# A change to a kernel

A Trainium2 kernel in raw Bass. Each change is traced through the code before it is run; then its result is given, and at the end why.

## The inputs

From the reference program:

~~~python
D_MODEL = 1024
BATCH = 1
SEQ = 512
DEPTH = 2
DEC_BATCH = 8
DEC_SEQ = 1
PAST_LEN = 2048
PAGE_SIZE = 128
N_A_LAYERS = DEPTH // 2
N_B_LAYERS = DEPTH - N_A_LAYERS
H_A = 4
DK_A = D_MODEL // 2 // H_A
DV_A = D_MODEL // H_A
QK_A = H_A * DK_A
VW_A = H_A * DV_A
GATE_RANK = 16
GATE_TAU = 16.0
GLA_CHUNK = 32
IN_A = 2 * QK_A + 2 * VW_A + GATE_RANK
H_B = 8
DH_B = D_MODEL // (2 * H_B)
DV_B = 2 * DH_B
KW_B = H_B * 2 * DH_B
VW_B = H_B * DV_B
Q_BLOCK = 128
N_EXPERTS = 16
N_GROUPS = 4
EXPERTS_PER_GROUP = N_EXPERTS // N_GROUPS
TOP_K = 2
D_FF_EXPERT = D_MODEL // 2
DEEPNORM_ALPHA = (2.0 * DEPTH) ** 0.25
DEEPNORM_BETA = (8.0 * DEPTH) ** -0.25
LN_EPS = 1e-5
RMS_EPS = 1e-6
NEG_BIG = -1e30
kernel_name = 'yoco_gla_diffattn_grouped_moe_step'
~~~

The reference program's inputs, by name, type and shape:

~~~text
x_prompt: float32 [1, 512, 1024]
x_sample: float32 [8, 1, 1024]
c_prompt: float32 [1, 1024]
c_sample: float32 [8, 1024]
state_gla: float32 [1, 8, 4, 128, 256]
cache_k: float32 [160, 128, 8, 128]
cache_v: float32 [160, 128, 8, 128]
page_table: int32 [8, 16]
w_ada: float32 [2, 1024, 6144]
b_ada: float32 [2, 6144]
ln_mix_g: float32 [2, 1024]
ln_mix_b: float32 [2, 1024]
ln_ffn_g: float32 [2, 1024]
ln_ffn_b: float32 [2, 1024]
w_in_a: float32 [1, 1024, 3088]
w_gate_up_a: float32 [1, 16, 512]
b_gate_a: float32 [1, 512]
gn_a: float32 [1, 256]
w_o_a: float32 [1, 1024, 1024]
w_ada_kv: float32 [1024, 2048]
b_ada_kv: float32 [2048]
w_kv: float32 [1024, 2048]
w_q_b: float32 [1, 1024, 1024]
lam_q1: float32 [1, 64]
lam_k1: float32 [1, 64]
lam_q2: float32 [1, 64]
lam_k2: float32 [1, 64]
subln_b: float32 [1, 128]
w_o_b: float32 [1, 1024, 1024]
w_router: float32 [1024, 16]
b_router: float32 [16]
w_exp_gate: float32 [2, 16, 1024, 512]
w_exp_up: float32 [2, 16, 1024, 512]
w_exp_down: float32 [2, 16, 512, 1024]
~~~

## The kernel

This version passes the check below. Parts that the changes do not touch are left out, as marked.

~~~python
import math
from contextlib import ExitStack, nullcontext
import numpy as np
import concourse.bass as bass
from concourse import mybir
F32 = mybir.dt.float32
I32 = mybir.dt.int32
ALU = mybir.AluOpType
ACT = mybir.ActivationFunctionType
AX = mybir.AxisListType
P = 128
D = 1024
KT = D // P
SEQ, NS = 512, 8
TOK = SEQ + NS
TILES = [(i, P) for i in range(SEQ // P)] + [(SEQ // P, NS)]
NTT = len(TILES)
PAST, PAGE = 2048, 128
PAGES = PAST // PAGE
HA, DKA, DVA, CH = 4, 128, 256, 32
# ... lines 21 to 27 left out
SLOT_TILES = (2 * TOK + NE * (P - 1)) // P
# ... lines 29 to 47 left out
def allocate(nc, ctx):
    m = Mem()
    def sb(name, shape, dt=F32):
        return ctx.enter_context(nc.sbuf_tensor(name, shape, dt))
    m.x = sb("x_res", [P, NTT, D])
    m.xt = sb("xt", [P, KT, SEQ + 32])
    m.M = sb("arena_m", [P, 8 * D])
    m.mod = m.M[:, 0:6 * D].rearrange("p (s v n) -> p s v n", v=3, n=D)
    m.lnr = view(m.M, 6 * D, 2, D)
    m.ident = sb("ident", [P, P])
    m.ones = sb("ones", [P, P])
    m.fold = sb("fold", [P, 32])
# ... lines 60 to 68 left out
    m.ct = view(m.small, 224, KT, 32)
    m.W = sb("arena_w", [P, 24576])
    m.R = sb("arena_r", [P, 9984])
    m.ps = [ctx.enter_context(nc.psum_tensor(f"ps{i}", [P, 512], F32)) for i in range(8)]
    m.psd = lambda n: m.ps[n]
    m.modD = nc.dram_tensor("mod_rows", (NVEC, NS + 1, D), F32).ap()
    m.xmD = nc.dram_tensor("xm_rows", (TOK, D), F32).ap()
# ... lines 76 to 80 left out
def view(t, off, *shape):
    n = int(np.prod(shape))
    v = t[:, off:off + n]
    if len(shape) == 2:
        return v.rearrange("p (a b) -> p a b", b=shape[1])
    if len(shape) == 3:
        return v.rearrange("p (a b c) -> p a b c", b=shape[1], c=shape[2])
    return v
def wait(eng, sem, value):
    if not isinstance(value, int) or value > 0:
        eng.wait_ge(sem, value)
def first_chunks(nc, ctx, m, name, src):
    m.wr = [view(m.W, u * 4096, KT, 512) for u in range(2)]
    return [(m.wr[c], src.rearrange("(p k) n -> p k n", k=KT)[:, :, c * 512:(c + 1) * 512],
             ctx.enter_context(m_semaphore(nc, f"{name}_w_in{c}"))) for c in range(2)]
def stage_constants(nc, ctx, m):
    s_z = ctx.enter_context(m_semaphore(nc, "const_filled"))
    s_id = ctx.enter_context(m_semaphore(nc, "ident_ok"))
    with nc.Block() as block:
        @block.gpsimd
        def _(g):
# ... lines 102 to 104 left out
            nc.gpsimd.memset(m.xt[:, :, TOK:SEQ + 32], 0.0)
# ... lines 106 to 109 left out
        def _(v):
            v.wait_ge(s_id, 1)
            nc.vector.tensor_reduce(out=m.fold[:, :], in_=m.ident[:, :].rearrange("p (g r) -> p r g", r=32), axis=AX.X, op=ALU.add)
def sample_parts(nc, m, bank, lhs, w):
    for k in range(KT):
        g = k % 4
        last = nc.tensor.matmul(bank[32 * g:32 * g + 32, :], lhs[:, k, :], w[:, k, :], start=(k < 4), stop=(k >= 4),
                                tile_position=(0, 32 * g))
    return last
def sample_sum(nc, m, bank, shares):
    return nc.tensor.matmul(bank[0:32, :], m.fold[:, :], shares, start=True, stop=True)
class Ada:
    COLS = 4 * 512
    STEPS = KT // 2
    def __init__(self, nc, ctx, m, a, name, groups, bufs, bias, rows, banks):
        sem = lambda n: ctx.enter_context(m_semaphore(nc, f"{name}_ada_{n}"))
        self.nc, self.m, self.groups = nc, m, groups
        self.bufs = [view(b, 0, 2, self.COLS) for b in bufs]
        self.bias, self.rows, self.banks = bias, rows, banks
        self.w_in = [sem(f"w_in{u}") for u in range(len(bufs))]
        self.b_in, self.used, self.mm, self.ev = (sem(n) for n in ("b_in", "used", "mm", "ev"))
# ... lines 131 to 137 left out
    def load(self, sp, s):
        n, q, u = s // self.STEPS, s % self.STEPS, s % len(self.bufs)
        if q == 0:
            wait(sp, self.mm, n)
            sp.dma_start(self.bias, self.src[n][1].unsqueeze(0)).then_inc(self.b_in, 16)
        wait(sp, self.used, s - len(self.bufs) + 1)
        sp.dma_start(self.bufs[u], self.src[n][0][:, 2 * q:2 * q + 2, :]).then_inc(self.w_in[u], 16)
    def product(self, pe, s):
        n, q, u = s // self.STEPS, s % self.STEPS, s % len(self.bufs)
        bank = self.banks[n % len(self.banks)]
        pe.wait_ge(self.w_in[u], 16 * (s // len(self.bufs) + 1))
        if q == 0:
            wait(pe, self.ev, n - len(self.banks) + 1)
            pe.wait_ge(self.b_in, 16 * n + 16)
            for g in range(4):
                self.nc.tensor.matmul(bank[32 * g:32 * g + 32, :], self.m.ones[0:1, 0:32], self.bias[:, 512 * g:512 * g + 512],
                                      start=True, stop=False, tile_position=(0, 32 * g))
        for k in range(2):
            for g in range(4):
                last = self.nc.tensor.matmul(bank[32 * g:32 * g + 32, :], self.m.ct[:, 2 * q + k, :],
                                             self.bufs[u][:, k, 512 * g:512 * g + 512], start=False,
                                             stop=(q == self.STEPS - 1 and k == 1), tile_position=(0, 32 * g))
        last.then_inc(self.used, 1)
        if q == self.STEPS - 1:
            pe.wait_ge(self.used, s + 1)
            pe.nop().then_inc(self.mm, 1)
    def evacuate(self, eng, copy, n):
# ... lines 165 to 167 left out
        copy(self.rows[u], self.banks[n % len(self.banks)][:, :]).then_inc(self.ev, 1)
    def store(self, eng, n):
        eng.wait_ge(self.ev, n + 1)
# ... lines 171 to 176 left out
def stage_ada(nc, ctx, m, a, load_x, ahead):
    sem = lambda n: ctx.enter_context(m_semaphore(nc, n))
# ... lines 179 to 182 left out
    ada = Ada(nc, ctx, m, a, "mix0", [0], [m.W[:, (2 + u) * 4096:(3 + u) * 4096] for u in range(4)], m.R[0:1, D:3 * D],
              [m.R[:, 3 * D:3 * D + 512]], [m.ps[1]])
    rows = ada.rows[0]
    NV = 2 * (NS + 1)
    vec_ps = m.ps[0][:, 0:KT * NV].rearrange("p (k n) -> p k n", n=NV)
    vec = view(m.R, 4 * D, KT, NV)
    half = Ada.STEPS // 2
    with nc.Block() as block:
        @block.sync
        def _(sp):
            sp.dma_start(crow[0:NS, :], a["c_sample"]).then_inc(c_in, 16)
            sp.dma_start(m.R[NS:NS + 1, 0:D], a["c_prompt"]).then_inc(c_in, 16)
            for q in range(half):
                ada.load(sp, q)
            sp.dma_start(m.x[:, 0:NTT - 1, :], load_x[0].rearrange("b (i p) n -> p (b i) n", p=P)).then_inc(x_in, 16)
            sp.dma_start(m.x[0:NS, NTT - 1, :], load_x[1].rearrange("b s n -> (b s) n")).then_inc(x_in, 16)
            for q in range(half, Ada.STEPS):
                ada.load(sp, q)
# ... lines 201 to 203 left out
        def _(pe):
# ... lines 205 to 211 left out
            for q in range(half):
                ada.product(pe, q)
# ... lines 214 to 221 left out
            for q in range(half, Ada.STEPS):
                ada.product(pe, q)
            pe.wait_ge(ada.ev, 1)
            columns = rows.rearrange("p (j k) -> p k j", k=KT)
            picks = m.ident[:, :].rearrange("p (v h r) -> p h v r", v=2, h=2)
            for k in range(KT):
                for h in range(2):
                    last = nc.tensor.matmul(vec_ps[64 * h:64 * h + 64, k, :].rearrange("p (v b) -> p v b", v=2), columns[:, k, :],
                                            picks[:, h, :, 0:NS + 1], start=True, stop=True, tile_position=(0, 64 * h))
            last.then_inc(vec_mm, 1)
        def x_copy(eng, copy, done, i, r, c):
            eng.wait_ge(x_tr, i + 1)
            copy(m.xt[:, 4 * c:4 * c + 4, i * P:i * P + r],
                 m.ps[2 + 2 * (i % 3) + c][:, :].rearrange("p (k t) -> p k t", t=P)[:, :, 0:r]).then_inc(done, 1)
        shift = lambda k: vec[:, k, NS:NS + 1]
        scale = lambda k: vec[:, k, NV - 1:NV]
        @block.vector
        def _(v):
            nc.vector.memset(m.ct, 0.0).then_inc(zeroed, 1)
            v.wait_ge(zeroed, 1)
            v.wait_ge(ct_ps, 1)
            nc.vector.tensor_copy(m.ct[:, :, 0:NS + 1], m.ps[0][:, 0:16 * KT].rearrange("p (k c) -> p k c", c=16)[:, :, 0:NS + 1]).then_inc(ct_ok, 1)
            for i, r in TILES:
                x_copy(v, nc.vector.tensor_copy, x_cp1, i, r, 1)
            v.wait_ge(vec_mm, 1)
            nc.vector.tensor_copy(vec[:, :, 0:NS + 1], vec_ps[:, :, 0:NS + 1])
            nc.vector.tensor_scalar(vec[:, :, NS + 1:NV], vec_ps[:, :, NS + 1:NV], 1.0, None, ALU.add).then_inc(vec_ok, 1)
            v.drain()
            v.wait_ge(x_cp0, NTT)
            v.wait_ge(x_cp1, NTT)
            for k in range(3, KT):
                nc.vector.tensor_scalar(m.xt[:, k, 0:SEQ], m.xt[:, k, 0:SEQ], scale(k), shift(k), ALU.mult, ALU.add)
            own = m.xt[:, :, SEQ:TOK]
            nc.vector.tensor_tensor(own, own, vec[:, :, NS + 1:NV - 1], ALU.mult)
            v.drain()
            nc.vector.tensor_tensor(own, own, vec[:, :, 0:NS], ALU.add)
        @block.scalar
        def _(s):
            for i, r in TILES:
                x_copy(s, nc.scalar.copy, x_cp0, i, r, 0)
            ada.evacuate(s, nc.scalar.copy, 0)
            s.wait_ge(vec_ok, 1)
            s.wait_ge(x_cp0, NTT)
            s.wait_ge(x_cp1, NTT)
            for k in range(3):
                nc.scalar.activation(m.xt[:, k, 0:SEQ], m.xt[:, k, 0:SEQ], ACT.Identity, scale=scale(k), bias=shift(k))
def modulation_rows(sp, m, vec, v0, v1, done):
    sp.dma_start(m.mod[0:NS, 1, v0:v1, :], m.modD[vec + v0:vec + v1, 0:NS, :].rearrange("v b n -> b v n")).then_inc(done, 16)
    sp.dma_start(m.mod[:, 0, v0:v1, :], m.modD[vec + v0:vec + v1, NS, :].partition_broadcast(P)).then_inc(done, 16)
def stage_gla_project(nc, ctx, m, a, ahead):
    sem = lambda n: ctx.enter_context(m_semaphore(nc, f"glap_{n}"))
    w_in = [loaded for _, _, loaded in ahead]
# ... lines 274 to 279 stand in the diff
    m.v = view(m.W, 8192, NTT, D)
    m.r = view(m.W, 13312, NTT, D)
    m.q = view(m.W, 18432, HA, TOK)
    m.k = view(m.W, 18432 + HA * TOK, HA, TOK)
# ... lines 284 to 292 stand in the diff
              [m.R[:, 6656 + 512 * u:7168 + 512 * u] for u in range(2)], [m.ps[6], m.ps[7], m.ps[2], m.ps[3]])
    with nc.Block() as block:
        @block.sync
        def _(sp):
            ada_next = {2: range(0, 5), 3: range(5, 9), 4: range(9, 13), 5: range(13, 16)}
            for c in range(1, 6):
                if c >= 2:
                    for step in ada_next[c]:
                        ada.load(sp, step)
                    if c - 2 < 2:
                        sp.wait_ge(qk_mm, HA * (c - 1))
                    else:
# ... lines 305 to 312 stand in the diff
        def _(pe):
            def own_parts(c):
                wait(pe, s_ev, c)
                sample_parts(nc, m, m.ps[4], m.xt[:, :, SEQ:SEQ + 32], m.wr[c]).then_inc(s_mm, 1)
            def own_sum(c):
                pe.wait_ge(s_sh, c + 1)
                sample_sum(nc, m, m.ps[5], shares).then_inc(s_sum, 1)
            def own_columns(c):
                pe.wait_ge(s_row, c + 1)
                for h in range(HA):
                    last = nc.tensor.transpose(m.ps[4][:, h * NS:(h + 1) * NS], own_rows[0:NS, h * P:(h + 1) * P], m.ident[0:NS, 0:NS])
                last.then_inc(s_tr, 1)
            for c in range(2):
                pe.wait_ge(w_in[c], 16)
                for h in range(HA):
                    n = c * HA + h
                    if n >= 2:
                        pe.wait_ge(qk_ev, n - 1)
                    for k in range(KT):
                        w = m.wr[c][:, k, h * P:(h + 1) * P]
                        last = nc.tensor.matmul(m.ps[n % 2][:, :], w, m.xt[:, k, 0:SEQ], start=(k == 0), stop=(k == KT - 1))
                    if h == HA - 1:
                        own_parts(c)
                        pe.wait_ge(s_mm, c + 1)
                        last = pe.nop()
                    last.then_inc(qk_mm, 1)
                    ada.product(pe, n)
                    if n == HA:
# ... lines 341 to 379 stand in the diff
        @block.scalar
        def _(s):
            for n in range(2 * HA):
                s.wait_ge(qk_mm, n + 1)
                dst = (m.q, m.k)[n // HA]
                scale = DKA ** -0.5 if n < HA else 1.0
                nc.scalar.activation(dst[:, n % HA, 0:SEQ], m.ps[n % 2][:, :], ACT.Copy, scale=scale).then_inc(qk_ev, 1)
# ... lines 387 to 393 stand in the diff
            s.wait_ge(ex, 1)
            nc.scalar.activation(t1, t1, ACT.Ln, bias=1.0).then_inc(ln, 1)
            for c in range(4):
                s.wait_ge(sh_mm, c + 1)
                wait(s, sm_mm, c)
                nc.scalar.copy(shares, m.ps[0][:, :]).then_inc(sh_cp, 1)
                for i in range(NTT - 1):
                    if c >= 2:
                        n = c * (NTT - 1) + i
                        s.wait_ge(vr_mm, n + 1)
                        nc.scalar.activation(m.r[:, i, (c - 2) * 512:(c - 1) * 512], m.ps[4 + n % 4][:, :], ACT.Silu).then_inc(r_ev, 1)
                s.wait_ge(sm_mm, c + 1)
                if c == 1:
                    nc.scalar.copy(m.v[32:32 + NS, NTT - 1, 512:1024], m.ps[1][0:NS, :])
                nc.scalar.activation((m.v, m.r)[c // 2][0:NS, NTT - 1, (c % 2) * 512:(c % 2 + 1) * 512], m.ps[1][0:NS, :],
                                     (ACT.Copy, ACT.Silu)[c // 2]).then_inc(sm_ev, 1)
                if 1 <= c <= 2:
                    ada.store(s, 1 + c)
            ada.finish(s)
        @block.vector
        def _(v):
            def own_shares(c):
                v.wait_ge(s_mm, c + 1)
                nc.vector.tensor_copy(shares, m.ps[4][:, :]).then_inc(s_sh, 1)
            def own_row(c):
                v.wait_ge(s_sum, c + 1)
                nc.vector.tensor_copy(own_rows, m.ps[5][0:32, :]).then_inc(s_row, 1)
            def own_done(c):
# ... lines 422 to 427 stand in the diff
            own_done(0)
# ... lines 429 to 442 stand in the diff
                    v.wait_ge(vr_mm, n + 1)
                    nc.vector.tensor_copy(m.v[:, i, c * 512:(c + 1) * 512], m.ps[4 + n % 4][:, :]).then_inc(v_ev, 1)
                if c == 1:
                    ada.evacuate(v, nc.vector.tensor_copy, 2)
                    v.wait_ge(ln, 1)
                    nc.vector.tensor_scalar(m.g, m.g, 0.0, None, ALU.min)
                    v.drain()
                    nc.vector.tensor_tensor(m.g, m.g, t1, ALU.subtract)
                    v.drain()
                    nc.vector.tensor_scalar(m.g, m.g, 1.0 / TAU, None, ALU.mult)
                    ada.evacuate(v, nc.vector.tensor_copy, 3)
def stage_gla_prompt(nc, ctx, m, a):
    sem = lambda n: ctx.enter_context(m_semaphore(nc, f"gla_{n}"))
    fill_ok, tab_ok, zero_ok = sem("fill_ok"), sem("tab_ok"), sem("zero_ok")
    dif_ok, exp_ok, fac_ok, kl_tr, kl_ok, at_mm, at_ok, ds_mm, s_ok, o_mm, o_ev, s_out = (
        sem(n) for n in ("dif_ok", "exp_ok", "fac_ok", "kl_tr", "kl_ok", "at_mm", "at_ok", "ds_mm", "s_ok", "o_mm",
                         "o_ev", "s_out"))
    y_fill = sem("y_fill")
    NSUB = P // CH
    NTL = SEQ // P
    off = [HA * TOK]
    def take(*shape):
        v = view(m.R, off[0], *shape)
        off[0] += int(np.prod(shape))
        return v
    cum, dmid, d1, d2, dlast = ([take(HA, P) for _ in range(2)] for _ in range(5))
    kls, ats = ([take(HA, P) for _ in range(2)] for _ in range(2))
    reset = take(HA, P)
    tri = take(1, P)[:, 0, :]
    S = [view(m.W, u * D, HA, DVA) for u in range(2)]
    QM, KM, L1, L2, QE, KL = ([view(m.W, 2 * D + (6 * u + j) * 512, HA, P) for u in range(2)] for j in range(6))
    eend = [m.small[:, 480 + 4 * u:484 + 4 * u] for u in range(2)]
    kl_ps = [m.ps[u][:, :].rearrange("p (h k) -> p h k", k=P) for u in range(2)]
    at_ps = [m.ps[2 + u][:, :].rearrange("p (h t) -> p h t", t=P) for u in range(2)]
    subs = lambda t: t.rearrange("p h (c t) -> p h c t", t=CH)
    halves = lambda t: t.rearrange("p h (c t) -> p h c t", t=P // 2)
    def odd_even(t):
        pairs = t.rearrange("p h (a b t) -> p h a b t", b=2, t=CH)
        return pairs[:, :, :, 0, :], pairs[:, :, :, 1, :]
    with nc.Block() as block:
        @block.gpsimd
        def _(g):
            nc.gpsimd.memset(reset, 1.0).then_inc(fill_ok, 1)
            nc.gpsimd.memset(tri, 1.0).then_inc(fill_ok, 1)
            g.wait_ge(fill_ok, 2)
# ... lines 488 to 491 left out
        def _(v):
            V = nc.vector
            def differences(i):
# ... lines 495 to 497 left out
                V.tensor_tensor_scan(cum[u].rearrange("p h t -> p (h t)"), reset.rearrange("p h t -> p (h t)"),
                                     m.gp[:, i, :, :].rearrange("p h t -> p (h t)"), 0.0, ALU.mult, ALU.add)
                v.drain()
                c4 = subs(cum[u])
                mid = c4[:, :, :, CH // 2 - 1:CH // 2].to_broadcast([P, HA, NSUB, CH])
# ... lines 503 to 505 left out
                edge = even[:, :, :, CH - 1:CH].to_broadcast([P, HA, NSUB // 2, CH])
# ... lines 507 to 509 left out
                middle = c2[:, :, 0, P // 2 - 1:P // 2].to_broadcast([P, HA, P // 2])
                V.tensor_tensor(e2[:, :, 0, :], middle, c2[:, :, 0, :], ALU.subtract)
                V.tensor_tensor(e2[:, :, 1, :], c2[:, :, 1, :], middle, ALU.subtract)
                V.tensor_tensor(dlast[u], cum[u][:, :, P - 1:P].to_broadcast([P, HA, P]), cum[u], ALU.subtract).then_inc(dif_ok, 1)
            def products(i):
                u, tok = i % 2, slice(i * P, (i + 1) * P)
# ... lines 516 to 527 left out
            def scores(i):
                v.wait_ge(at_mm, i + 1)
                wait(v, o_mm, i - 1)
                V.tensor_tensor(ats[i % 2], at_ps[i % 2], tri.unsqueeze(1).to_broadcast([P, HA, P]), ALU.mult).then_inc(at_ok, 1)
# ... lines 532 to 598 left out
        def _(pe):
            def factors(i):
# ... lines 601 to 607 left out
                for h in range(HA):
                    for c in range(NSUB):
                        r = slice(c * CH, (c + 1) * CH)
                        nc.tensor.matmul(at_ps[u][r, h, r], KM[u][:, h, r], QM[u][:, h, r], start=True, stop=True,
                                         tile_position=(0, c * CH))
                    for c in range(0, NSUB, 2):
                        s_, t_ = slice(c * CH, (c + 1) * CH), slice((c + 1) * CH, (c + 2) * CH)
                        nc.tensor.matmul(at_ps[u][s_, h, t_], L1[u][:, h, s_], L1[u][:, h, t_], start=True, stop=True,
                                         tile_position=(0, c * CH))
                for h in range(HA):
                    last = nc.tensor.matmul(at_ps[u][0:P // 2, h, P // 2:P], L2[u][:, h, 0:P // 2], L2[u][:, h, P // 2:P],
                                            start=True, stop=True, tile_position=(0, 0))
# ... lines 620 to 646 left out
        def _(sp):
            most = 2 * MIN_PAIRS * P
            sp.dma_start(m.yD[most:SLOTS, :].rearrange("(t p) n -> p t n", p=P),
                         m.lnr[:, 0:1, :].to_broadcast([P, (SLOTS - most) // P, D])).then_inc(y_fill, 16)
# ... lines 651 to 654 left out
def stage_gla_sample(nc, ctx, m, a):
    sem = lambda n: ctx.enter_context(m_semaphore(nc, f"glas_{n}"))
# ... lines 657 to 659 left out
    st = view(m.W, 0, NS * HA, DVA)
    off = HA * TOK
    eg = view(m.R, off, HA, NS)
    qsel = view(m.R, off + 32, HA, NS * NS)
# ... lines 664 to 666 left out
    with nc.Block() as block:
        @block.sync
        def _(sp):
            for n in range(NS // 2):
                c = slice(2 * n * HA, 2 * (n + 1) * HA)
# ... lines 672 to 686 left out
        def _(s):
            nc.scalar.activation(eg, m.gs, ACT.Exp).then_inc(eg_ok, 1)
        @block.vector
        def _(v):
            nc.vector.memset(qsel, 0.0)
            v.drain()
            nc.vector.tensor_copy(qsel[:, :, 0:NS * NS:NS + 1], m.q[:, :, SEQ:TOK]).then_inc(qs_ok, 1)
# ... lines 694 to 709 left out
        def _(pe):
            pe.wait_ge(dg_ok, 2)
            pe.wait_ge(qs_ok, 1)
            def spread(b):
                if b >= 2:
                    pe.wait_ge(s_ok, b - 1)
                for n in range(2):
                    nc.tensor.matmul(m.ps[2 * (b % 2) + n][:, :], sel[n][:, b * P:(b + 1) * P],
                                     m.v[32 * n:32 * n + NS, NTT - 1, n * 512:(n + 1) * 512], start=True, stop=True,
                                     tile_position=(32 * n, 0)).then_inc(vb_mm, 1)
            spread(0)
            for b in range(NS):
# ... lines 722 to 724 left out
                for h in range(HA):
                    last = nc.tensor.matmul(m.ps[4 + h][32 * h:32 * h + NS, 0:DVA], qsel[:, h, b * NS:(b + 1) * NS],
                                            st[:, b * HA + h, :], start=(b == 0), stop=(b == NS - 1),
                                            tile_position=(0, 32 * h))
            last.then_inc(o_mm, 1)
def stage_mix_output(nc, ctx, m, name, groups, gain, gate_r, factor, w_o, ln_rows, gate_vec, next_vec, router, w_at=0):
    sem = lambda n: ctx.enter_context(m_semaphore(nc, f"{name}_{n}"))
    gn_in, w_in, eps_ok, sq_ok, sd_ok, row_ok, tr, cp, mm, ev, sh_mm, sh_cp = (sem(n) for n in
        ("gn_in", "w_in", "eps_ok", "sq_ok", "sd_ok", "row_ok", "tr", "cp", "mm", "ev", "sh_mm", "sh_cp"))
# ... lines 734 to 741 left out
    w = view(m.W, w_at, KT, D)
    order = [TILES[-1]] + TILES[:-1]
    ln = LayerNorm(nc, ctx, m, name)
    with nc.Block() as block:
# ... lines 746 to 765 left out
        def _(s):
            def transposed(s, n):
                i, r = order[n % NTT]
                s.wait_ge(tr, n + 1)
                for c in range(2):
                    last = nc.scalar.copy(m.xt[:, 4 * c:4 * c + 4, i * P:i * P + r],
# ... lines 772 to 794 left out
        def _(v):
# ... lines 796 to 832 left out
            for n, (i, r) in enumerate(order):
# ... lines 834 to 838 left out
                nc.vector.tensor_tensor(row, row, gn[0:r, :].unsqueeze(1).to_broadcast([r, groups, width]), ALU.mult)
                v.drain()
                last = nc.vector.tensor_tensor(row, row, ss[0:r, i, :].unsqueeze(2).to_broadcast([r, groups, width]), ALU.mult)
# ... lines 842 to 849 left out
            for n, (i, r) in enumerate(order):
                v.wait_ge(mm, n + 1)
                banks = (6, 7) if n == 0 else (4, 5) if n % 2 else (6, 7)
                ln.mixed(v, i, r, [m.ps[b] for b in banks]).then_inc(ev, 1)
# ... lines 854 to 856 left out
        def _(pe):
# ... lines 858 to 874 left out
            def project(n):
                i, r = order[n]
                pe.wait_ge(cp, n + 1)
                wait(pe, ev, n - 1)
                for c in range(2):
                    for k in range(KT):
                        last = nc.tensor.matmul(m.ps[(4 if n % 2 else 6) + c][0:r, :], m.xt[:, k, i * P:i * P + r],
# ... lines 882 to 887 left out
            for n in range(2):
                last = sample_parts(nc, m, m.ps[4 + n], m.xt[:, :, SEQ:SEQ + 32], w[:, :, n * 512:(n + 1) * 512])
# ... lines 890 to 904 left out
class LayerNorm:
    def __init__(self, nc, ctx, m, name):
        sem = lambda n: ctx.enter_context(m_semaphore(nc, f"{name}_ln_{n}"))
# ... lines 908 to 911 left out
    def mixed(self, v, i, r, halves):
        nc, m = self.nc, self.m
        for n in range(2):
            c = slice(n * 512, (n + 1) * 512)
# ... lines 916 to 952 left out
def expert_weights(nc, ctx, m, l, a):
    return [(n, [view(m.W, (2 * j + u) * 4096, k, 4096 // k) for u in range(2)], a[f"w_exp_{n}"][l],
             [ctx.enter_context(m_semaphore(nc, f"moe{l}_{n}_in{u}")) for u in range(2)], k)
            for j, (n, k) in enumerate((("gate", KT), ("up", KT), ("down", FF // P)))]
def load_expert(sp, m, weights, tile, u, free=None):
# ... lines 958 to 963 left out
class Router:
    def __init__(self, nc, ctx, m, l, a):
        self.w_in = ctx.enter_context(m_semaphore(nc, f"route{l}_w_in"))
        self.wr, self.br = view(m.R, 9 * D, KT, 32), m.R[:, 9 * D + KT * 32:9 * D + KT * 32 + NE]
        self.ahead = [(self.wr[:, :, 0:NE], a["w_router"].rearrange("(p k) n -> p k n", k=KT), self.w_in),
                      (self.br, a["b_router"].partition_broadcast(P), self.w_in)]
def stage_route(nc, ctx, m, l, a, weights, router):
    sem = lambda n: ctx.enter_context(m_semaphore(nc, f"route{l}_{n}"))
    ln_in, tab, mm, ev, sel_ok, rk_mm, hot_ok, idx_mm, tri_ok = (sem(n) for n in
        ("ln_in", "tab", "mm", "ev", "sel_ok", "rk_mm", "hot_ok", "idx_mm", "tri_ok"))
    w_in, wr, br = router.w_in, router.wr, router.br
    ex_ok, wz_ok, sh_mm, sh_cp = (sem(n) for n in ("ex_ok", "wz_ok", "sh_mm", "sh_cp"))
    off = [2 * D]
    def take(*shape):
        v = view(m.R, off[0], *shape)
# ... lines 979 to 982 left out
    before, fresh, chosen = (take(NE, NTT + 1) for _ in range(3))
    taken = chosen[:, :, 1:].rearrange("p e i -> p i e")
    GS, GM = take(NTT, NG), take(NTT, NG)
# ... lines 986 to 993 left out
    nt, start, end, zero16 = (take(1, NE)[:, 0, :] for _ in range(4))
# ... lines 995 to 1005 left out
    with nc.Block() as block:
# ... lines 1007 to 1033 left out
        def _(pe):
            pe.wait_ge(w_in, 32)
            pe.wait_ge(wz_ok, 1)
            for k in range(KT):
                g = k % 4
                for bank, t0, n in ((m.ps[0], 0, SEQ), (m.ps[1], SEQ, 32)):
                    last = nc.tensor.matmul(bank[32 * g:32 * g + 32, 0:n], wr[:, k, :], m.xt[:, k, t0:t0 + n],
                                            start=(k < 4), stop=(k >= 4), tile_position=(0, 32 * g))
            last.then_inc(sh_mm, 1)
            pe.wait_ge(sh_cp, 2)
            for i, r in TILES:
                last = nc.tensor.matmul(m.ps[2][0:r, i * NE:(i + 1) * NE], shares[:, i * P:i * P + r], m.fold[:, 0:NE],
# ... lines 1046 to 1060 left out
        def _(s):
            s.wait_ge(sh_mm, 1)
            nc.scalar.copy(shares[:, 0:SEQ], m.ps[0][:, :]).then_inc(sh_cp, 1)
            s.wait_ge(ev, 1)
            nc.scalar.activation(E, L, ACT.Exp).then_inc(ex_ok, 1)
        @block.vector
        def _(v):
# ... lines 1068 to 1072 left out
            def bc(x):
                return x.unsqueeze(2).to_broadcast([P, NTT, x.shape[-1] if False else NE])
            V.memset(wr[:, :, NE:32], 0.0).then_inc(wz_ok, 1)
# ... lines 1076 to 1086 left out
            for t0, n, r in ((0, NTT - 1, P), (NTT - 1, 1, NS)):
                V.tensor_tensor(L[0:r, t0:t0 + n, :], m.ps[2][0:r, t0 * NE:(t0 + n) * NE].rearrange("p (i e) -> p i e", e=NE),
                                br[0:r, :].unsqueeze(1).to_broadcast([r, n, NE]), ALU.add)
# ... lines 1090 to 1092 left out
            V.tensor_tensor(L, L, bc(A1), ALU.subtract).then_inc(ev, 1)
# ... lines 1094 to 1102 left out
            gs, g3 = (x.rearrange("p i g -> p (i g)") for x in (GS, G3))
            V.tensor_tensor(hi, two[:, :, :, 0], two[:, :, :, 1], ALU.max)
            tt(both, two[:, :, :, 0], two[:, :, :, 1], ALU.add)
            V.tensor_tensor(gs, hi[:, :, 0], hi[:, :, 1], ALU.add)
            tt(g3, both[:, :, 0], both[:, :, 1], ALU.max)
            tt(gs, gs, g3, ALU.max)
            v.wait_ge(tab, 11)
            def first_of(onehot, score, best, weights, n):
                V.tensor_reduce(out=best, in_=score, axis=AX.X, op=ALU.max)
                v.drain()
                tt(onehot, score, best.unsqueeze(2).to_broadcast([P, NTT, n]), ALU.is_equal)
                tt(onehot, onehot, weights.unsqueeze(1).to_broadcast([P, NTT, n]), ALU.mult)
                V.tensor_reduce(out=A3, in_=onehot, axis=AX.X, op=ALU.max)
                v.drain()
                tt(onehot, onehot, A3.unsqueeze(2).to_broadcast([P, NTT, n]), ALU.is_equal)
            first_of(GM, GS, A1, w4, NG)
            tt(e4, e4, GM.unsqueeze(3).to_broadcast([P, NTT, NG, EPG]), ALU.mult)
            V.scalar_tensor_tensor(out=e4, in0=GM.unsqueeze(3).to_broadcast([P, NTT, NG, EPG]), scalar=-1.0, in1=e4,
# ... lines 1121 to 1137 left out
            tt(over, m.ps[5][:, 0:NE].unsqueeze(2).to_broadcast([P, NE, NTT - 1]), steps.unsqueeze(1).to_broadcast([P, NE, NTT - 1]),
# ... lines 1139 to 1157 left out
            V.tensor_tensor(far, m.ps[3][:, 0:NTT * NE].rearrange("p (i e) -> p i e", e=NE),
                            room.unsqueeze(1).to_broadcast([P, NTT, NE]), ALU.is_ge)
# ... lines 1160 to 1164 left out
            V.tensor_tensor(RK, m.ps[3][:, 0:NTT * NE].rearrange("p (i e) -> p i e", e=NE),
                            first.unsqueeze(1).to_broadcast([P, NTT, NE]), ALU.add)
            v.drain()
            tt(far, far, lim.unsqueeze(1).to_broadcast([P, NTT, NE]), ALU.mult)
# ... lines 1169 to 1175 left out
            tt(reached, slot1.unsqueeze(2).to_broadcast([P, NJ, SLOT_TILES + 1]),
               tile0.unsqueeze(1).to_broadcast([P, NJ, SLOT_TILES + 1]), ALU.is_ge)
# ... lines 1178 to 1182 left out
            tt(by_choice, by_choice, tok.unsqueeze(1).unsqueeze(3).to_broadcast([P, 2, NTT, SLOT_TILES]), ALU.mult)
# ... lines 1184 to 1186 left out
            tt(one, end[0:1].unsqueeze(1).to_broadcast([1, MORE, NE]), tix[0:1, 0:MORE].unsqueeze(2).to_broadcast([1, MORE, NE]), ALU.is_le)
# ... lines 1188 to 1195 left out
            tt(one, start[0:1].unsqueeze(1).to_broadcast([1, MORE, NE]), tix[0:1, 0:MORE].unsqueeze(2).to_broadcast([1, MORE, NE]), ALU.is_le)
            tt(cmp2[0:1], lim[0:1].unsqueeze(1).to_broadcast([1, MORE, NE]), tix[0:1, 0:MORE].unsqueeze(2).to_broadcast([1, MORE, NE]), ALU.is_gt)
# ... lines 1198 to 1211 left out
def stage_experts(nc, ctx, m, l, weights):
    sem = lambda n: ctx.enter_context(m_semaphore(nc, f"moe{l}_{n}"))
# ... lines 1214 to 1221 left out
    xgt = [view(m.R, 2 * D + u * D, KT, P) for u in range(2)]
# ... lines 1223 to 1225 left out
    ht = [view(m.R, 8 * D + u * FF, FT, P) for u in range(2)]
# ... lines 1227 to 1239 left out
    with nc.Block() as block:
# ... lines 1241 to 1263 left out
        def _(pe):
# ... lines 1265 to 1279 left out
            def both_halves(done, full, product):
                product(0).then_inc(done, 1)
                with pe.If_ne(full.val, 0):
                    product(1).then_inc(done, 1)
# ... lines 1284 to 1287 left out
            def down(u, n, wd_value, full):
# ... lines 1289 to 1292 left out
                def product(a):
                    for k in range(FT):
                        for c in range(2):
                            at = 64 * (a if c == 0 else 1 - a)
                            last = nc.tensor.matmul(psy[c][at:at + 64, :], ht[u][:, k, 64 * (1 - a):64 * (2 - a)],
                                                    wd[u][:, k, c * 512:(c + 1) * 512],
                                                    start=(k == 0), stop=(k == FT - 1), tile_position=(0, at))
                    return last
                both_halves(d_mm, full, product)
            def step(i, u, t):
# ... lines 1303 to 1309 left out
                def product(a):
                    for k in range(KT):
                        for ps, w, at in ((psg, wg, 64 * a), (psu, wu, 64 * (1 - a))):
                            last = nc.tensor.matmul(ps[at:at + 64, :], xgt[u][:, k, 64 * a:64 * (a + 1)], w[u][:, k, :],
                                                    start=(k == 0), stop=(k == KT - 1), tile_position=(0, at))
                    return last
                both_halves(gu_mm, full, product)
# ... lines 1317 to 1367 left out
        def _(v):
            V = nc.vector
            for bank in (psg, psu, *psy):
                last = V.memset(bank[:, :], 0.0)
# ... lines 1372 to 1386 left out
def stage_combine(nc, ctx, m, l, a, stores=None, ada_groups=(), vectors=(), dec=None):
    sem = lambda n: ctx.enter_context(m_semaphore(nc, f"comb{l}_{n}"))
# ... lines 1389 to 1393 left out
    ada = ada_groups and Ada(nc, ctx, m, a, f"comb{l}", ada_groups, [m.W[:, (2 + u) * 4096:(3 + u) * 4096] for u in range(4)],
# ... lines 1395 to 1398 left out
    with nc.Block() as block:
        @block.tensor
        def _(pe):
            for step in range(len(ada_groups) * Ada.STEPS):
                ada.product(pe, step)
# ... lines 1404 to 1425 left out
        def _(v):
# ... lines 1427 to 1438 left out
            if rows:
                v.wait_ge(vec_tr, len(rows))
                own = view(m.small, 224, len(rows), KT * NS).rearrange("p v (k b) -> p v k b", b=NS)
# ... lines 1442 to 1447 left out
        def _(s):
# ... lines 1449 to 1458 left out
            for n in range(len(ada_groups)):
                ada.evacuate(s, nc.scalar.copy, n)
                ada.store(s, n)
            if ada_groups:
                ada.finish(s)
        @block.sync
        def _(sp):
            for n, row in enumerate(rows):
                sp.dma_start(row, m.modD[vectors[n], :, :]).then_inc(vec_in, 16)
            for step in range(len(ada_groups) * Ada.STEPS):
                ada.load(sp, step)
# ... lines 1470 to 1479 left out
class Decoder:
# ... lines 1481 to 1488 left out
    def __init__(self, nc, m):
        self.A = [view(m.W, u * KT * self.CW, KT, self.CW) for u in range(4)]
        self.w_in = [nc.alloc_semaphore(name=f"dec_w_in{u}") for u in range(4)]
# ... lines 1492 to 1507 left out
def stage_decoder(nc, ctx, m, a, dec):
    sem = lambda n: ctx.enter_context(m_semaphore(nc, f"at_{n}"))
# ... lines 1510 to 1525 left out
    kk, vv, qt = view(m.W, 8192, NQ, D), view(m.W, 12288, NQ, D), view(m.W, 16384, HB, SEQ)
    kp = [m.W[:, 20480 + u * D:20480 + (u + 1) * D] for u in range(4)] + [m.R[:, u * D:(u + 1) * D] for u in range(4)]
    vp = [m.M[:, u * D:(u + 1) * D] for u in range(8)]
    own_w = [view(m.M, u * KT * dec.CW, KT, dec.CW) for u in range(4)]
# ... lines 1530 to 1532 left out
    def take(*shape):
        v = view(m.R, off[0], *shape)
# ... lines 1535 to 1543 left out
    m.v = view(m.W, 3072, NTT, D)
    xtf = m.xt[:, :, :].rearrange("p k t -> p (k t)")
# ... lines 1546 to 1548 left out
    xsq = m.xt[:, :, SEQ:SEQ + 32]
# ... lines 1550 to 1558 left out
    own = view(m.small, 224, 4, KT * NS).rearrange("p v (k b) -> p v k b", b=NS)
# ... lines 1560 to 1569 left out
    PSO, MISC, SIDE, ITEM, OWN = [m.ps[0], m.ps[1]], m.ps[2], m.ps[3], [m.ps[4], m.ps[5], m.ps[6]], [m.ps[7], m.ps[3]]
# ... lines 1571 to 1577 left out
    with nc.Block() as block:
        @block.sync
        def _(sp):
            sp.dma_start(pt, a["page_table"].rearrange("b j -> (b j)").unsqueeze(0)).then_inc(pt_in, 16)
# ... lines 1582 to 1618 left out
        def _(g):
# ... lines 1620 to 1630 left out
            g.dma_start(qb[1], m.qsD[1:2, :].to_broadcast([P, D])).then_inc(q_in[1], 16)
            for n in range(PAGES * NS):
# ... lines 1633 to 1640 left out
                if j % GRP == 0:
                    if j == 8 and 1 <= b < NS - 1:
                        g.wait_ge(ks_ok, PAGES * b)
                        g.dma_start(qb[(b + 1) % 2], m.qsD[b + 1:b + 2, :].to_broadcast([P, D])).then_inc(q_in[(b + 1) % 2], 16)
# ... lines 1645 to 1652 left out
        def _(pe):
            rows, heads = [0], [0]
            def own_parts(c):
# ... lines 1656 to 1661 left out
                bank = OWN[c % 2]
# ... lines 1663 to 1665 left out
                for k in range(KT):
                    g = k % GRP
                    last = nc.tensor.matmul(bank[32 * g:32 * g + 32, 0:CW], x[:, k, :], w[:, k, :], start=(k < GRP), stop=(k >= GRP),
                                            tile_position=(0, 32 * g))
                last.then_inc(sp_mm, 1)
            def own_sum(c):
                wait(pe, spv_cp, min(c + 1, QCH))
                wait(pe, spa_cp, c + 1 - QCH)
                nc.tensor.matmul(OWN[c % 2][64:96, CW:2 * CW], m.fold[:, :], shares[c % 2], start=True, stop=True,
                                 tile_position=(0, 64)).then_inc(ss_mm, 1)
# ... lines 1676 to 1681 left out
            def unit(u):
                c, part, n = u // 2, u % 2, item_of(u)
                wait(pe, it_ev, n - 2)
                bank, w = ITEM[n % 3], dec.A[c % 4]
                pe.wait_ge(dec.w_in[c % 4], 16 * (c // 4 + 1))
                if c < QCH:
                    if u == 0:
                        pe.wait_ge(it_ev, KT)
                    for k in range(KT):
                        last = nc.tensor.matmul(bank[:, :], w[:, k, part * P:(part + 1) * P], m.xt[:, k, 0:SEQ],
                                                start=(k == 0), stop=(k == KT - 1))
                else:
                    if u == 2 * QCH:
                        pe.wait_ge(it_ev, item_of(u))
                    for i in range(2):
                        t = slice((2 * part + i) * P, (2 * part + i + 1) * P)
                        for k in range(KT):
                            last = nc.tensor.matmul(bank[:, i * CW:(i + 1) * CW], m.xt[:, k, t], w[:, k, :],
                                                    start=(k == 0), stop=(k == KT - 1))
                last.then_inc(it_mm, 1)
            def values(v):
# ... lines 1703 to 1707 left out
                for n in range(2):
                    for g in range(GRP):
                        last = nc.tensor.matmul(PSO[n][32 * g:32 * g + C, :], PR[b % 2][:, GRP * q + g, :],
                                                vp[GRP * (v % 2) + g][:, n * 512:(n + 1) * 512], start=(q == 0),
                                                stop=(q == 3 and g > 0), tile_position=(0, 32 * g))
                if q == 3:
                    pe.wait_ge(vn_in, 16 * b + 16)
                    for n in range(2):
                        last = nc.tensor.matmul(PSO[n][0:C, :], PR[b % 2][32:33, PAGES, :], vn[:, n * 512:(n + 1) * 512],
                                                start=False, stop=True, tile_position=(32, 0))
                last.then_inc(pv_mm, 1)
            def row(b):
# ... lines 1720 to 1723 left out
                for h in range(HB):
                    g = h % GRP
                    last = nc.tensor.matmul(SIDE[32 * g:32 * g + 1, h // GRP * DVB:(h // GRP + 1) * DVB], cm[b % 2][:, h:h + 1],
                                            om[:, h * DVB:(h + 1) * DVB], start=True, stop=True, tile_position=(0, 32 * g))
# ... lines 1728 to 1751 left out
            def scores(u):
# ... lines 1753 to 1758 left out
                for j in range(2):
                    r = slice(j * DHB, (j + 1) * DHB)
# ... lines 1761 to 1763 left out
            def turn(u):
# ... lines 1765 to 1767 left out
                for j in range(i + 1):
                    block = slice(j * P, (j + 1) * P)
# ... lines 1770 to 1806 left out
            for g in range(1, dec.SLOTS + 4):
# ... lines 1808 to 1812 left out
                if g == 3:
                    pe.wait_ge(sn_ok, 1)
                    for b in range(NS):
                        last = nc.tensor.matmul(MISC[32:33, 256 + b * C:256 + (b + 1) * C], m.ident[64:64 + NS, 64 + b:65 + b], snew,
                                                start=True, stop=True, tile_position=(64, 32))
# ... lines 1818 to 1847 left out
        def _(s):
# ... lines 1849 to 1857 left out
            def x_copy(n, k, vec):
                s.wait_ge(it_mm, n + 1)
                nc.scalar.activation(m.xt[:, k, 0:SEQ], ITEM[n % 3][:, :], ACT.Identity, scale=col[:, vec + 1, k:k + 1],
                                     bias=col[:, vec, k:k + 1]).then_inc(it_ev, 1)
            def unit_out(u):
                c, part, n = u // 2, u % 2, item_of(u)
                s.wait_ge(it_mm, n + 1)
                bank = ITEM[n % 3]
                if c < QCH:
                    nc.scalar.activation(qt[:, u, :], bank[:, :], ACT.Copy, scale=DHB ** -0.5).then_inc(it_ev, 1)
                else:
                    c0 = (c - QCH) % QCH
                    nc.scalar.copy((kk, vv)[c // QCH - 1][:, 2 * part:2 * part + 2, c0 * CW:(c0 + 1) * CW],
                                   bank[:, :].rearrange("p (i n) -> p i n", n=CW)).then_inc(it_ev, 1)
# ... lines 1872 to 1977 left out
        def _(v):
# ... lines 1979 to 2023 left out
            def lower(b):
                v.wait_ge(mb_mm, b + 1)
                V.tensor_tensor(S[b % 2], S[b % 2], MISC[:, P:P + C].unsqueeze(1).to_broadcast([P, NP, C]), ALU.subtract).then_inc(sh_ok, 1)
            def total(b):
# ... lines 2028 to 2030 left out
                V.tensor_copy(lw[:, :, 0:C], lsum.unsqueeze(1).to_broadcast([P, GRP, C])).then_inc(l_ok, 1)
# ... lines 2032 to 2060 left out
            def block_scores(u):
# ... lines 2062 to 2070 left out
                V.tensor_reduce(out=mx[u % NB], in_=view(m.W, 1024 * (u % NB), 2, 512)[:, :, 0:w], axis=AX.X, op=ALU.max,
# ... lines 2072 to 2103 left out
            for g in range(0, dec.SLOTS + 4):
# ... lines 2105 to 2116 left out
                if g == 1:
                    v.wait_ge(nd_ok, 1)
                    for h in range(HB):
                        V.tensor_scalar(bt[:, :, 2 * h:2 * h + 2], nd.unsqueeze(2).to_broadcast([P, PAGES, 2]),
# ... lines 2121 to 2129 left out
                if g == 3:
                    V.tensor_reduce(out=odd1, in_=m.fold[:, 1:C:2], axis=AX.X, op=ALU.add)
                    V.tensor_reduce(out=mask, in_=m.fold[:, 0:C].rearrange("p (h m) -> p h m", m=2), axis=AX.X, op=ALU.add)
# ... lines 2133 to 2151 left out
            V.memset(m.xt[:, :, TOK:SEQ + 32], 0.0)
# ... lines 2153 to 2201 left out
~~~

## The check

Each version is built for the chip and then run in the instruction-level simulator with its race detector on. The run must end, and the outputs must be finite and agree with the reference within bounds. A version can fail by a data race, a semaphore race, a deadlock, NaN or inf, wrong values, a read of memory that it has not written, or a refusal by the build. The simulator fills memory that was never written with NaN and refuses most reads of bytes that still belong to an earlier tile.

## Change 1, to the kernel above

~~~diff
--- before.py
+++ after.py
@@ -274,6 +274,7 @@
     g_in, qk_mm, qk_ev, vr_mm, v_ev, r_ev, gd_mm, gd_ev, z_mm, z_ev, ab, ex, ln = (sem(n) for n in
         ("g_in", "qk_mm", "qk_ev", "vr_mm", "v_ev", "r_ev", "gd_mm", "gd_ev", "z_mm", "z_ev", "abs", "exp", "ln"))
     sh_mm, sh_cp, sm_mm, sm_ev = (sem(n) for n in ("sh_mm", "sh_cp", "sm_mm", "sm_ev"))
+    gd_zero, gd_cp, gd_sum = (sem(n) for n in ("gd_zero", "gd_cp", "gd_sum"))
     s_mm, s_sh, s_sum, s_row, s_tr, s_ev = (sem(n) for n in ("own_mm", "own_shares", "own_sum", "own_row", "own_tr", "own_ev"))
     shares = m.R[:, 6144:6656]
     own_rows = m.W[0:32, 8192:8704]
@@ -284,9 +285,11 @@
     m.g = m.R[:, 0:HA * TOK]
     m.gp, m.gs = view(m.R, 0, SEQ // P, HA, P), view(m.R, HA * SEQ, HA, NS)
     t1 = m.R[:, HA * TOK:2 * HA * TOK]
-    wgd = view(m.R, 2 * HA * TOK, KT, 16)
-    wgu = m.R[0:16, 2 * HA * TOK + 128:2 * HA * TOK + 640]
-    gd = m.R[0:16, 2 * HA * TOK + 640:2 * HA * TOK + 640 + TOK]
+    wgd = view(m.R, 2 * HA * TOK, KT, 32)
+    wgu = m.R[:, 2 * HA * TOK + 256:2 * HA * TOK + 768]
+    gd = m.R[:, 2 * HA * TOK + 768:2 * HA * TOK + 768 + TOK]
+    gd_parts = t1[:, 0:TOK]
+    fold4 = m.fold[:, :].unsqueeze(1).to_broadcast([P, 4, 32])
     bg = m.small[:, 0:HA]
     w_src = a["w_in_a"][0].rearrange("(p k) n -> p k n", k=KT)
     ada = Ada(nc, ctx, m, a, "glap", [2, 4, 12, 6], [m.M[:, u * 4096:(u + 1) * 4096] for u in range(2)], m.R[0:1, 7680:7680 + Ada.COLS],
@@ -305,8 +308,11 @@
                         sp.wait_ge(vr_mm, (NTT - 1) * (c - 3))
                     sp.dma_start(m.wr[c % 2], w_src[:, :, c * 512:(c + 1) * 512]).then_inc(w_in[c % 2], 16)
                 if c == 1:
-                    sp.dma_start(wgd, w_src[:, :, 3072:3088]).then_inc(g_in, 16)
-                    sp.dma_start(wgu, a["w_gate_up_a"][0]).then_inc(g_in, 16)
+                    sp.dma_start(wgd[:, :, 0:16], w_src[:, :, 3072:3088]).then_inc(g_in, 16)
+                    sp.dma_start(wgu[0:16, :], a["w_gate_up_a"][0]).then_inc(g_in, 16)
+                    for h in range(1, HA):
+                        sp.dma_start(wgu[32 * h:32 * h + 16, h * P:(h + 1) * P],
+                                     a["w_gate_up_a"][0][:, h * P:(h + 1) * P]).then_inc(g_in, 16)
                     with nc.allow_non_contiguous_dma(reason="512 gate offsets, one per partition and head"):
                         sp.dma_start(bg, a["b_gate_a"][0].rearrange("(h p) -> p h", p=P)).then_inc(g_in, 16)
         @block.tensor
@@ -341,39 +347,55 @@
                         own_sum(0)
                     if n == HA + 1:
                         own_columns(0)
-            pe.wait_ge(g_in, 48)
+            pe.wait_ge(g_in, 16 * (HA + 2))
+            pe.wait_ge(gd_zero, 1)
             pe.wait_ge(qk_ev, 2 * HA)
             for k in range(KT):
-                nc.tensor.matmul(m.ps[0][0:16, :], wgd[:, k, :], m.xt[:, k, 0:SEQ], start=(k == 0), stop=(k == KT - 1))
-                last = nc.tensor.matmul(m.ps[1][0:16, 0:NS], wgd[:, k, :], m.xt[:, k, SEQ:TOK],
-                                        start=(k == 0), stop=(k == KT - 1))
+                g = k % 4
+                for bank, t0, n in ((m.ps[0], 0, SEQ), (m.ps[1], SEQ, NS)):
+                    last = nc.tensor.matmul(bank[32 * g:32 * g + 32, 0:n], wgd[:, k, :], m.xt[:, k, t0:t0 + n],
+                                            start=(k < 4), stop=(k >= 4), tile_position=(0, 32 * g))
             last.then_inc(gd_mm, 1)
             own_sum(1)
-            pe.wait_ge(gd_ev, 1)
-            for h in range(HA):
-                if h >= 1:
-                    pe.wait_ge(z_ev, h)
-                nc.tensor.matmul(m.ps[2][:, :], wgu[:, h * P:(h + 1) * P], gd[:, 0:SEQ], start=True, stop=True)
-                nc.tensor.matmul(m.ps[3][:, 0:NS], wgu[:, h * P:(h + 1) * P], gd[:, SEQ:TOK],
-                                 start=True, stop=True).then_inc(z_mm, 1)
+            pe.wait_ge(gd_cp, 1)
+            nc.tensor.matmul(m.ps[2][:, :], fold4, gd_parts[:, 0:SEQ], start=True, stop=True)
+            nc.tensor.matmul(m.ps[3][:, 0:NS], fold4, gd_parts[:, SEQ:TOK], start=True, stop=True).then_inc(gd_sum, 1)
             own_columns(1)
             pe.wait_ge(s_ev, 2)
+            def tokens(c, i):
+                n = c * (NTT - 1) + i
+                wait(pe, *((v_ev, n - 3) if n - 4 < 2 * (NTT - 1) else (r_ev, n - 3 - 2 * (NTT - 1))))
+                if n == 2:
+                    pe.wait_ge(ada.ev, 2)
+                    pe.wait_ge(z_ev, 1)
+                for k in range(KT):
+                    last = nc.tensor.matmul(m.ps[4 + n % 4][:, :], m.xt[:, k, i * P:(i + 1) * P],
+                                            m.wr[c % 2][:, k, :], start=(k == 0), stop=(k == KT - 1))
+                last.then_inc(vr_mm, 1)
+                if n >= 2 and n < 10:
+                    ada.product(pe, 2 * HA + n - 2)
+            def gates():
+                pe.wait_ge(gd_ev, 1)
+                pe.wait_ge(ada.ev, 2)
+                for h in range(HA):
+                    r = slice(32 * h, 32 * h + 16)
+                    nc.tensor.matmul(m.ps[h][:, :], wgu[r, h * P:(h + 1) * P], gd[r, 0:SEQ], start=True, stop=True,
+                                     tile_position=(32 * h, 0))
+                for h in range(HA):
+                    last = nc.tensor.matmul(m.ps[6][:, h * NS:(h + 1) * NS], wgu[0:16, h * P:(h + 1) * P], gd[0:16, SEQ:TOK],
+                                            start=True, stop=True, tile_position=(0, 0))
+                last.then_inc(z_mm, 1)
             for c in range(4):
                 pe.wait_ge(w_in[c % 2], 16 * (c // 2 + 2))
+                if c == 0:
+                    tokens(0, 0)
+                    gates()
+                    tokens(0, 1)
+                    pe.wait_ge(z_ev, 1)
                 wait(pe, sh_cp, c)
                 sample_parts(nc, m, m.ps[0], m.xt[:, :, SEQ:SEQ + 32], m.wr[c % 2]).then_inc(sh_mm, 1)
-                for i in range(NTT - 1):
-                    n = c * (NTT - 1) + i
-                    wait(pe, *((v_ev, n - 3) if n - 4 < 2 * (NTT - 1) else (r_ev, n - 3 - 2 * (NTT - 1))))
-                    if n == 2:
-                        pe.wait_ge(ada.ev, 2)
-                        pe.wait_ge(z_ev, HA)
-                    for k in range(KT):
-                        last = nc.tensor.matmul(m.ps[4 + n % 4][:, :], m.xt[:, k, i * P:(i + 1) * P],
-                                                m.wr[c % 2][:, k, :], start=(k == 0), stop=(k == KT - 1))
-                    last.then_inc(vr_mm, 1)
-                    if n >= 2 and n < 10:
-                        ada.product(pe, 2 * HA + n - 2)
+                for i in range(2 if c == 0 else 0, NTT - 1):
+                    tokens(c, i)
                 pe.wait_ge(sh_cp, c + 1)
                 wait(pe, sm_ev, c)
                 sample_sum(nc, m, m.ps[1], shares).then_inc(sm_mm, 1)
@@ -387,7 +409,7 @@
                 if n == HA:
                     ada.store(s, 0)
             ada.store(s, 1)
-            s.wait_ge(z_ev, HA)
+            s.wait_ge(z_ev, 1)
             nc.scalar.activation(t1, m.g, ACT.Abs).then_inc(ab, 1)
             s.wait_ge(ab, 1)
             nc.scalar.activation(t1, t1, ACT.Exp, scale=-1.0).then_inc(ex, 1)
@@ -422,6 +444,7 @@
                 v.wait_ge(s_tr, c + 1)
                 nc.vector.tensor_scalar((m.q, m.k)[c][:, :, SEQ:TOK], m.ps[4][:, 0:HA * NS].rearrange("p (h b) -> p h b", b=NS),
                                         (DKA ** -0.5, 1.0)[c], None, ALU.mult).then_inc(s_ev, 1)
+            nc.vector.memset(wgd[:, :, 16:32], 0.0).then_inc(gd_zero, 1)
             own_shares(0)
             ada.evacuate(v, nc.vector.tensor_copy, 0)
             own_row(0)
@@ -429,14 +452,18 @@
             own_shares(1)
             ada.evacuate(v, nc.vector.tensor_copy, 1)
             v.wait_ge(gd_mm, 1)
-            nc.vector.tensor_copy(gd[:, 0:SEQ], m.ps[0][0:16, :])
-            nc.vector.tensor_copy(gd[:, SEQ:TOK], m.ps[1][0:16, 0:NS]).then_inc(gd_ev, 1)
+            nc.vector.tensor_copy(gd_parts[:, 0:SEQ], m.ps[0][:, :])
+            nc.vector.tensor_copy(gd_parts[:, SEQ:TOK], m.ps[1][:, 0:NS]).then_inc(gd_cp, 1)
             own_row(1)
+            v.wait_ge(gd_sum, 1)
+            nc.vector.tensor_copy(gd[:, 0:SEQ], m.ps[2][:, :])
+            nc.vector.tensor_copy(gd[:, SEQ:TOK], m.ps[3][:, 0:NS]).then_inc(gd_ev, 1)
+            own_done(1)
+            v.wait_ge(z_mm, 1)
             for h in range(HA):
-                v.wait_ge(z_mm, h + 1)
-                nc.vector.tensor_scalar(m.gp[:, :, h, :], m.ps[2][:, :].rearrange("p (i t) -> p i t", t=P), bg[:, h:h + 1], None, ALU.add)
-                nc.vector.tensor_scalar(m.gs[:, h, :], m.ps[3][:, 0:NS], bg[:, h:h + 1], None, ALU.add).then_inc(z_ev, 1)
-            own_done(1)
+                nc.vector.tensor_scalar(m.gp[:, :, h, :], m.ps[h][:, :].rearrange("p (i t) -> p i t", t=P), bg[:, h:h + 1], None, ALU.add)
+            nc.vector.tensor_tensor(m.gs, m.ps[6][:, 0:HA * NS].rearrange("p (h b) -> p h b", b=NS),
+                                    bg.unsqueeze(2).to_broadcast([P, HA, NS]), ALU.add).then_inc(z_ev, 1)
             for c in range(2):
                 for i in range(NTT - 1):
                     n = c * (NTT - 1) + i
~~~

### Trace

1. Hunks, in order.
 - New semaphores `gd_zero`, `gd_cp`, `gd_sum`.
 - `wgd` becomes [P,8,32]. `wgu` and `gd` become 128 partitions tall. `gd_parts` lies in `t1`. `fold4` is a broadcast of `m.fold`.
 - SP: loads into `wgd[:, :, 0:16]` and `wgu[0:16]`, plus three block loads at partitions 32, 64, 96.
 - PE: column-tiled gate-down into banks 0 and 1. The fold goes to banks 2 and 3. `tokens` and `gates` are helpers; gates use banks 0-3 and 6. `z_ev` now counts 1.
 - ScalarE: `s.wait_ge(z_ev, 1)`.
 - VectorE: a memset of `wgd[:, :, 16:32]`.
 - VectorE: copies to `gd_parts` and `gd`, `own_done(1)` moved earlier, and bias adds from banks 0-3 and 6.

2. Layout in `m.R`. HA*TOK = 2080, so `m.g` is 0:2080 and `t1` is 2080:4160. `wgd` is 4160:4416, `wgu` 4416:4928 and `gd` 4928:5448. `shares` starts at 6144, the ada rows at 6656, and the bias at 7680:9728, inside 9984. `gd_parts` is 2080:2600. Nothing overlaps except `gd_parts` with `t1`, which is intended.

3. Does anything else use `t1` while `gd_parts` lives? ScalarE writes `t1` with Abs only after `z_ev` 1. VectorE increments that after `z_mm`, and PE reaches `z_mm` after `gd_ev`, which follows `gd_sum`. The fold matmuls have therefore finished reading.

4. Load count. The SP increments are `wgd`, `wgu`, three blocks and `bg`: 6 x 16 = 96. PE waits for 16 * (HA + 2) = 96, the full total, so every piece has landed. The block for h has 16 rows and 128 columns on both sides.

5. Are the padded weights written before use? `wgd[:, :, 0:16]` comes from the DMA and `wgd[:, :, 16:32]` from the memset. PE waits on `g_in` and on `gd_zero` 1. The two writers touch disjoint bytes. The router's passing code fills `wr[:, :, NE:32]` beside its load in the same way. The memset is first in the VectorE stream with no wait ahead of it, so PE cannot starve on it.

6. Gate-down accumulation. For k=0..3, g=k and start is true; for k=4..7, g=k-4 and start is false. Could the start for g=1 clear the bits of g=0 in bank 0? The Trainium skill's PSUM page says the clear covers the bank times the quadrants written, and each product writes just one quadrant of 32 partitions. The k=4 product adds to k=0, and k=7 to k=3. Bank 1 does the same over 8 columns. All 128 partitions are written. Both banks were released by `qk_ev` = 8.

7. The fold. `m.fold[p, r]` is 1 where p mod 32 = r. `fold4` has shape [128,4,32], which is 128 stationary columns, so output row 32a+r is the sum of the four shares of row r. The result is replicated in every group, and rows 16..31 of each group are zero. `gd` rows 32h..32h+15 thus hold the full gate-down product.

 Is a stationary operand with a zero-step middle dimension legal? Its partition comes from dim 0, and the later dims are step/count pairs, which is what an operand encodes. The shape product is 128, matching the output's partitions. Printed passing code has multi-dimension moving operands but only plain stationary ones. The Trainium skill does not say that a builder refuses this form, so some risk stays.

8. Banks 2 and 3. The fold writes them before ada groups 2 and 3, whose banks are `m.ps[2], m.ps[3]`. VectorE copies both out and then raises `gd_ev`. `gates` waits for `gd_ev` 1 before overwriting them. Ada step 8 starts at n=2, after `z_ev` 1, so bank 2 has been read again by then. Step 12, which takes bank 3, comes later still.

9. Gate products. For h=3, r is 96:112, `wgu[96:112, 384:512]` was loaded by the h=3 DMA, and `gd[96:112]` is written. K=16 at `tile_position=(96, 0)` matches the start partition. Do products from different row tiles meet in one bank? They go to `m.ps[h]`, four different banks, and the sample products all use row tile 0 in bank 6 with disjoint columns 0:8 to 24:32. Repeated starts there clear bits but no data, and none of these products accumulates. Their weights `wgu[0:16, h*P:...]` come from the full first load.

10. Bank 6 held ada group 0 and bank 7 group 1. `pe.wait_ge(ada.ev, 2)` inside `gates` covers bank 6. `tokens(0,0)` uses bank 4, whose last reader is `own_done(1)`, covered by `s_ev` 2. `tokens(0,1)` uses bank 5, whose reader `own_row(1)` is covered by `s_row` 2 in `own_columns(1)`. `tokens(0,2)` takes bank 6 after `z_ev` 1.

11. Sample work in bank 0 at c=0. VectorE may still be reading bank 0 for h=0 bias. `pe.wait_ge(z_ev, 1)` stands before `sample_parts`. `z_ev` is attached to the last VectorE instruction of a strict FIFO engine, following the four bias reads. Bank 1 is covered by the same wait. While VectorE reads banks 0-3 and 6, PE may run only `tokens(0,1)`, in bank 5.

12. Cyclic waits. PE: `gd_mm`, then `own_sum(1)`, which needs `s_sh` 2, then `gd_cp`, fold, `own_columns(1)` on `s_row` 2, and `s_ev` 2. VectorE: `own_shares(1)`, evacuate 1, parts copy, `own_row(1)` on `s_sum` 2, `gd_sum`, `gd` copy, `own_done(1)` on `s_tr` 2, `z_mm`. Each wait's producer comes earlier in the other stream. `tokens(0,0)` needs chunk 2 (`w_in[0]` 32), loaded after `qk_mm` 4, so it does not depend on the gates.

 Token trips: n=0 to 3 have non-positive `v_ev` values. n=4 waits for `v_ev` 1, and VectorE meets it from `vr_mm` 1 after its bias adds. n=9 runs ada step 15. n=12 waits for `r_ev` 1. Each n still occurs once, 0..15, and in order.

13. The `own_rows` overlap with `m.v` at `m.W` 8192: VectorE's first `m.v` write follows `own_done(1)`, whose `s_tr` 2 shows that the transposes read `own_rows`. `shares` is rewritten by ScalarE only after `sh_mm` 1, a later PE product than `own_sum(1)`.

14. Bias operands. Bank 6 as [P,4,8], `bg` broadcast to [P,4,8] and `m.gs` [P,4,8] agree, with one PSUM input. `bg` has landed, since `z_mm` follows PE's 96 wait. The four tensor_scalar shapes are the old ones, with bank h replacing bank 2. ScalarE's Abs needs all of `m.g`, and `z_ev` on the last VectorE write covers it.

15. Weighing. No open race, cycle or unwritten read was found, and the arithmetic equals the old product with a different summation order. The riskiest new access is `gates` reusing banks 0-3 and 6, closed by `pe.wait_ge(gd_ev, 1)`, `pe.wait_ge(ada.ev, 2)` and the `z_ev` wait before `sample_parts`. What remains is the builder's acceptance of `fold4` as a stationary operand. The forecast is a pass.

Verdict before the run: it passes the check (chance of passing: 84 in 100).

### Result

The version was refused by the build.

~~~text
AssertionError: matmul: the stationary operand (lhsT) lowers to [[32, 128], [0, 4], [1, 32]], which must be a [K, M] pattern with exactly one free dimension (got 3 dims including the partition dim); slice or rearrange lhsT so its free dims merge (the compiler back end: "RHS AP can only have one free dimension")
  line 2226, in kernel: build(nc, a)
  line 2191, in build: stage_gla_project(nc, ctx, m, a, w_first)
  line 318, in stage_gla_project: @block.tensor
  line 361, in _: nc.tensor.matmul(m.ps[2][:, :], fold4, gd_parts[:, 0:SEQ], start=True, stop=True)
~~~

## Trying a fix

The build refuses the first fold product. `fold4` views `m.fold`, whose row is 32 elements, through `to_broadcast([P, 4, 32])`, so it lowers to 128 partitions at step 32, then step 0 count 4 and step 1 count 32. Merging the two free dims would need an outer step of 32, not 0, but `lhsT` may have only one. The change's `fold4` line set this off; step 7 raised it only as a risk. The bank 3 product takes the same operand and would be refused too. A repair must supply 128 real columns holding `m.fold` four times. In `m.R`, `gd` ends at 4928 + 520 = 5448 and `shares` starts at 6144, so 5448:5576 is unused in this stage. One copy there serves both products and keeps the replicated `gd`.

~~~diff
--- before.py
+++ after.py
@@ -290,5 +290,5 @@
     gd = m.R[:, 2 * HA * TOK + 768:2 * HA * TOK + 768 + TOK]
     gd_parts = t1[:, 0:TOK]
-    fold4 = m.fold[:, :].unsqueeze(1).to_broadcast([P, 4, 32])
+    fold4 = m.R[:, 2 * HA * TOK + 768 + TOK:2 * HA * TOK + 896 + TOK]
     bg = m.small[:, 0:HA]
     w_src = a["w_in_a"][0].rearrange("(p k) n -> p k n", k=KT)
@@ -445,4 +445,5 @@
                 nc.vector.tensor_scalar((m.q, m.k)[c][:, :, SEQ:TOK], m.ps[4][:, 0:HA * NS].rearrange("p (h b) -> p h b", b=NS),
                                         (DKA ** -0.5, 1.0)[c], None, ALU.mult).then_inc(s_ev, 1)
+            nc.vector.tensor_copy(fold4.rearrange("p (a r) -> p a r", r=32), m.fold[:, :].unsqueeze(1).to_broadcast([P, 4, 32]))
             nc.vector.memset(wgd[:, :, 16:32], 0.0).then_inc(gd_zero, 1)
             own_shares(0)
~~~

`fold4` is now a plain 128-column slice, one free dim at step 1. VectorE fills it before the memset that raises `gd_zero`, and PE waits for that before the fold, so the signal on the later VectorE instruction covers the copy, as the paired `vec` writes before `vec_ok` already do. No count changes, and 5448:5576 stays clear of `gd` and `shares`. The remaining risk is a later fault in the gates or bank reuse that the refusal hid. Chance of passing: 86 in 100.

The patched version passed the check.

The pass confirms that the refusal came from the stationary view, and no fault behind it appeared in the check; the patched version was not run on a chip. The patch cures the fault: both fold products now read written columns, and the change's replicated `gd` is kept. It gives up only 128 columns of `m.R` and adds one VectorE copy before `gd_zero`. The try said that a repair must supply 128 real columns; that is too strict. Four products per bank with `m.fold[:, :]` as the stationary operand, each written to its own 32 partitions at `tile_position=(0, 32 * g)`, would also meet the build's rule. No other printed stationary operand needs the same repair.

## Why change 1 failed

The rule comes from the build's message: a stationary operand must be a [K, M] pattern with a single free dimension. Two free dims, each of count above 1, merge only if the outer step equals the inner count times the inner step. Before the change this stage passed `m.fold[:, :]` and `wgd[:, k, :]` as stationary operands, each one run of columns, so the rule was met. The patch changes the operand itself, so it is a cure and not a silenced check.

On a chip. The build refuses this version, so no program exists and nothing reaches a chip.

The trace in hindsight. Step 7 went wrong where it asked "Is a stationary operand with a zero-step middle dimension legal?" and answered that "the later dims are step/count pairs, which is what an operand encodes". That is the general limit of an operand, taken without support as enough for the stationary one. The product of the shape, 128, was checked; whether the free dims merge was not.

The step itself noted that printed stationary operands are plain. Each one, such as `wgd[:, k, :]`, `m.xt[:, k, i * P:i * P + r]` or `m.fold[:, :]`, reduces to one free dim. Extra dims that do not merge appear on the moving side: in the `vec_ps` product `picks[:, h, :, 0:NS + 1]` is moving, while the stationary `columns[:, k, :]` is a single strided dim.

The steps of `fold4` could be formed from the printed definition. Step 15 named this risk but put `gates` first as the riskiest access; the patched version passed with `gates` unchanged. The arithmetic of the fold in step 7 and the layout in step 2 hold, and the patched version rests on both.

To carry over. When a matmul's stationary operand becomes a broadcast or rearranged view, write out its [step, count] list and check that all free dims merge into one. A zero-step dim of count above 1 in front of a unit-step run does not merge, so write the repeated columns out in memory first, or issue one product per repeat with the plain operand.
